# A change to a kernel

A Trainium2 kernel in Tile. Each change is traced through the code before it is run; then its result is given, and at the end why.

## The inputs

From the reference program:

~~~python
D_MODEL = 1024
BATCH = 1
SEQ = 512
DEPTH = 2
HEAD_DIM = 64
N_HEADS = D_MODEL // HEAD_DIM
N_KV_HEADS = 4
GROUP = N_HEADS // N_KV_HEADS
HQ = N_HEADS * HEAD_DIM
HKV = N_KV_HEADS * HEAD_DIM
N_A_LAYERS = DEPTH // 2
N_B_LAYERS = DEPTH - N_A_LAYERS
SWA_WINDOW = 128
Q_BLOCK = 128
N_BRANCH = 3
CMP_LEN = 32
CMP_STRIDE = 16
CMP_HIDDEN = 256
SEL_BLOCK = 64
SEL_TOP = 8
SEL_FORCE_LOCAL = 2
SEL_CHUNK = 32
NSA_WINDOW = 512
NUM_BUCKETS = 32
MAX_DISTANCE = 128
EPS = 1e-6
NEG = -1e30
FORCE_BONUS = 1e6
A_IN = 2 * HQ + 2 * HKV
B_IN = HQ + N_BRANCH * N_HEADS + N_BRANCH * HQ
CHUNK = 64
ML_HEADS = 4
ML_HD = 256
ML_W = ML_HEADS * ML_HD
ML_CONV = 4
GLA_HEADS = 4
GLA_DK = 64
GLA_DV = 128
GLA_WK = GLA_HEADS * GLA_DK
GLA_W = GLA_HEADS * GLA_DV
GLA_RANK = 16
GLA_TAU = 16.0
DSA_HEADS = 4
DSA_HD = 128
DSA_W = DSA_HEADS * DSA_HD
IDX_HEADS = 8
IDX_DIM = 64
TOPK_MAX = 256
REL_BUCKETS = 32
REL_MAX_DIST = 128
D_MIX = ML_W + GLA_W + DSA_W
_drawn_inputs = setup_inputs
def setup_inputs(seed=0):
    out = dict(first_inputs(seed))
    for name, value in second_inputs(seed + 1).items():
        if name != "x":
            out[name + "_2"] = value
    return out
def setup_inputs(seed=0):
    import zlib
    import numpy as np
    out = dict(_drawn_inputs(seed))
    spreads = {}
    factors = {'a_norm': 7.055,
     'a_q_gain': 8.0,
     'a_k_gain': 8.0,
     'kv_norm': 8.0,
     'kv_k_gain': 8.0,
     'cmp_k_pos': 8.0,
     'b_norm': 8.0,
     'b_q_gain': 8.0,
     'ml_conv_b_2': 200.0,
     'ml_b_i_2': 172.282,
     'ml_norm_g_2': 38.416,
     'gla_b_a_2': 64.0,
     'gla_norm_g_2': 56.776,
     'dsa_q_g_2': 64.0,
     'dsa_k_g_2': 64.0,
     'rel_bias_2': 200.0,
     'a_sink': 3.007,
     'cmp_v_pos': 8.0,
     'norm_g_2': 8.0,
     'ml_conv_w_2': 2.81,
     'ml_b_f_2': 2.989,
     'gla_w_a_2': 8.0}
    for name, (base, spread) in spreads.items():
        noise = np.random.default_rng([zlib.crc32(name.encode()), seed]).standard_normal(out[name].shape)
        drawn = base * np.exp(spread * noise) if base else spread * noise
        out[name] = jnp.asarray(drawn.astype(out[name].dtype))
    for name, factor in factors.items():
        out[name] = (out[name] * factor).astype(out[name].dtype)
    return out
~~~

## The kernel

This version passes the check below. Parts that the changes do not touch are left out, as marked.

~~~python
import math
from contextlib import ExitStack
import numpy as np
import concourse.bass as bass
import concourse.tile as tile
from concourse import bacc, mybir
from concourse._compat import with_exitstack
F32 = mybir.dt.float32
F32R = mybir.dt.float32r
I32 = mybir.dt.int32
AF = mybir.ActivationFunctionType
OP = mybir.AluOpType
# ... lines 13 to 16 left out
SEQ = 512
NT = 4
P = 128
NEG = -1e30
# ... lines 21 to 32 left out
def constants():
# ... lines 34 to 45 left out
    c["c_line_b"] = line(bucket_causal(dist), dist < 0, 31)
    c["c_line_d"] = line(bucket_both(-dist), np.zeros(384, bool), 15)
    q, k = np.meshgrid(np.arange(P), np.arange(-8, 8), indexing="ij")
    dc = (q - 16 * k - 31).T.reshape(-1)
    c["c_cmp"] = line(bucket_causal(dc), dc < 0, 31).reshape(33, 16, P)
    kk, qq = np.meshgrid(np.arange(P), np.arange(P), indexing="ij")
    c["c_tri"] = np.where(kk <= qq, 0.0, NEG).astype(np.float32)
# ... lines 53 to 60 left out
class Ctx:
    def __init__(s, ctx, tc, ia, oa):
        s.ctx, s.tc, s.nc, s.ia, s.oa = ctx, tc, tc.nc, ia, oa
# ... lines 64 to 68 left out
        s.tmpp = s.pool("tmp", 4)
        s.small = s.small_x = s.pool("small_x", 2)
        s.dram = ctx.enter_context(tc.tile_pool(name="dram", bufs=1, space=DRAM))
# ... lines 72 to 74 left out
        s.xhi = s.xp.tile([P, 8, SEQ], F32R, name="xhi")
        s.xlo = s.xp.tile([P, 8, SEQ], F32R, name="xlo")
# ... lines 77 to 79 left out
    def pool(s, name, bufs, **kw):
        return s.stack.enter_context(s.tc.tile_pool(name=name, bufs=bufs, reuse_waits="tile", **kw))
    def bank(s, tag, bufs):
        return s.ps.tile([P, 512], F32, name="b_" + tag, tag=tag, bufs=bufs)
    def banks(s, name, t, sc):
        s.PSB = {"g": 2, "t": t, "s": sc, "o": 1}
        s.ps = s.pool(name, 1, space=PSUM)
    def tmp(s, name):
        return s.tmpp.tile([P, 512], F32, name=name, tag="tmp")
# ... lines 89 to 91 left out
    def epage(s):
        return s.tmpp.tile([P, 512], F32, name="E", tag="E", bufs=s.EB)
# ... lines 94 to 103 left out
    def rstd(s, ss, n, width, tag, bufs=2):
        nc = s.nc
        v, h, t = [s.small.tile([P, n], F32, name=f"r{c}", tag=f"r{c}{n}") for c in "vht"]
        nc.vector.tensor_scalar(v, ss, 1.0 / width, EPS, op0=OP.mult, op1=OP.add)
        nc.vector.tensor_scalar(h, ss, -0.5 / width, -0.5 * EPS, op0=OP.mult, op1=OP.add)
        y = s.small.tile([P, n], F32, name="rr", tag=tag, bufs=bufs)
        nc.vector.tensor_scalar(y.bitcast(I32), v.bitcast(I32), -0.5, 1597463007.0, op0=OP.mult, op1=OP.add)
        for _ in range(3):
# ... lines 112 to 115 left out
                nc.vector.tensor_tensor(t, t, h, OP.mult)
            nc.vector.scalar_tensor_tensor(y, t, 1.5, y, op0=OP.add, op1=OP.mult)
        return y
    def bcast_row(s, pool, src, n, name, **kw):
        t = pool.tile([P, n], F32, name=name, **kw)
        s.nc.sync.dma_start(t, bass.AP(tensor=src.tensor, offset=src.offset, ap=[[0, P], [1, n]]))
        return t
    RAW, HI = 3, 5
    def w(s, key):
        if not s.pieces:
            s.prefetch(0, 1)
        while s.coming:
            s.coming.pop(0)[1]()
        name, w = s.pieces
        assert name == key, (name, key)
        n = sum(len(a) // (4 if a[0][2] <= 256 else 2) for a in w)
        s.gone, s.units = 0, s.next_units
        s.prefetch(n, -(-w[0][0][2] // P))
        w = [[(h, l) for h, l, _ in a] for a in w]
# ... lines 135 to 141 stand in the diff
            return
        name, args = s.plan.pop(0)
        s.pieces = name, [[] for _ in args]
        s.next_units = sum(-(-a[3] // P) * a[2] * 3 for a in args)
        free = lambda i: 0 if i < 0 else 1 - (1 - (i + 1) / max(held, 1)) / blocks
        i = 0
        for out, (segs, kt0, nkt, width, *gain) in zip(s.pieces[1], args):
            ku = 4 if width <= 256 else 2
            for u in range(0, nkt, ku):
                load, split = s.piece(out, segs, kt0, u, min(ku, nkt - u), ku, width, *gain)
                if i >= s.RAW:
                    s.coming.insert(-1, (s.coming[-2][0], load))
                else:
                    s.coming.insert(i, (0, load))
                s.coming.append((max(s.EARLY if held else 0, free(i - s.HI + held)), split))
                i += 1
        s.progress(0)
    def progress(s, n):
        s.gone += n
        if s.behind:
            work, every = s.behind
            s.behind_at += n
            while s.behind and s.behind_at >= every:
                s.behind_at -= every
                if next(work, None) is None:
                    s.behind = None
        while s.coming and s.gone >= s.coming[0][0] * s.units:
            s.coming.pop(0)[1]()
    def piece(s, out, segs, kt0, u, n, ku, width, gain=None):
        nc = s.nc
        c = slice(0, width)
        view = lambda t: t.rearrange("p a b -> p (a b)").rearrange("p (k c) -> p k c", k=ku)
        t = []
        def load():
            raw = view(s.wp.tile([P, 2, 512], F32, name="wraw", tag="wraw", bufs=s.RAW))
            t.append(raw)
            if sum(g[2] for g in segs) < width:
                nc.gpsimd.memset(raw[:, :n, c], 0.0)
            for src, col, w, at in segs:
                src2 = src[(kt0 + u) * P:(kt0 + u + n) * P, col:col + w].rearrange("(k p) c -> p k c", p=P)
                nc.sync.dma_start(raw[:, :n, at:at + w], src2)
# ... lines 183 to 189 stand in the diff
                    js = slice(j, j + max(1, h // 2))
                    nc.vector.tensor_tensor(lo[:, js, c], raw[:, js, c], hi[:, js, c].bitcast(F32), OP.subtract)
            else:
                g = gain[:, u:u + n]
                for j in range(n):
                    nc.scalar.activation(hi[:, j, c], raw[:, j, c], AF.Copy, scale=g[:, j:j + 1])
                for j in range(h):
                    nc.vector.scalar_tensor_tensor(lo[:, j, c], raw[:, j, c], g[:, j:j + 1], hi[:, j, c].bitcast(F32), op0=OP.mult, op1=OP.subtract)
                if h < n:
                    nc.gpsimd.tensor_tensor(raw[:, h:n, c], raw[:, h:n, c], g[:, h:, None].to_broadcast([P, n - h, width]), OP.mult)
            for j in range(h, n, max(1, n // 2)):
                js = slice(j, j + max(1, n // 2))
                nc.gpsimd.tensor_tensor(lo[:, js, c], raw[:, js, c], hi[:, js, c].bitcast(F32), OP.subtract)
            for j in range(n):
                out.append((hi[:, j], lo[:, j], width))
        return load, split
    def gemm_n_slices(s, wts, width, evac, lhs=None, toks=range(NT), tag="g"):
        nc = s.nc
        lhs = lhs or (lambda k, t: (s.xhi[:, k, t * P:(t + 1) * P], s.xlo[:, k, t * P:(t + 1) * P]))
        for t in toks:
            ps = s.bk(tag)
            n = len(wts)
            for k, (h, l) in enumerate(wts):
# ... lines 213 to 219 left out
                if k % 4 == 3 or k == n - 1:
                    yield 3 * (k % 4 + 1)
    def gemm_n(s, *args, **kw):
        for _ in s.gemm_n_slices(*args, **kw):
            pass
    def gemm_t_slices(s, wts, cols, evac, tag="g"):
        nc = s.nc
        for c in cols:
            ps = s.bk(tag)
            n = len(wts)
            for k, (h, l) in enumerate(wts):
# ... lines 231 to 236 left out
                if k % 4 == 3:
                    yield 12
    def x_rstd(s, t):
        nc = s.nc
        small, s.small = s.small, s.small_x
        ss = s.small.tile([P, 3], F32, name="ss1", tag="ss1")
        for h in range(2):
            sq = s.tmp("sq")
# ... lines 245 to 247 left out
        s.small = small
        return r
    rows = None
    def gain_rows(s, gain):
        rows = [s.epage() for _ in range(2)]
# ... lines 253 to 255 left out
    def norm_x(s, gain=None):
# ... lines 257 to 259 left out
        for t in range(NT):
            r = s.x_rstd(t)
            for h in range(2):
                xs = s.tmp("xs")
# ... lines 264 to 281 left out
        pt = s.bk("t")
# ... lines 283 to 285 left out
        pt = s.bk("t")
# ... lines 287 to 297 left out
    def toeplitz(s, table33, nh, line, name):
        nc = s.nc
        ln = s.epage()[:33, :384]
        nc.sync.dma_start(ln, s.ia[line])
        d = s.dram.tile([s.COPIES, nh, 384], F32, name=name)
        n = min(s.COPIES, P // nh)
        for c in range(0, s.COPIES, n):
            ps = s.bk("t")
            nc.tensor.matmul(ps[:n * nh, :384], table33[:, :n * nh], ln, start=True, stop=True)
            sb = s.epage()[:n * nh, :384]
            nc.vector.tensor_copy(sb, ps[:n * nh, :384])
            nc.sync.dma_start(d[c:c + n].rearrange("q h u -> (q h) u"), sb)
        return d
    def toeplitz_read(s, out, d, h0, nh):
        w = d.shape[1] * 384
        for h in range(nh):
            s.nc.sync.dma_start(out[:, h], bass.AP(tensor=d.tensor, offset=d.offset + (h0 + h) * 384 + 127,
                                                   ap=[[w - 16, 8], [w - 1, 16], [1, 256]]))
    def table33(s, src, nh, name):
        nc, n = s.nc, min(s.COPIES, P // nh)
        t = s.cst.tile([33, n * nh], F32, name=name)
        nc.sync.dma_start(t[:32, :nh], src)
# ... lines 320 to 337 stand in the diff
        th = s.tmp("th") if th is None else th
        nc.scalar.activation(th[:, :w], ps, AF.Tanh, scale=0.5)
        nc.vector.scalar_tensor_tensor(out, th[:, :w], 1.0, ps, op0=OP.add, op1=OP.mult)
    def sumsq(s, out, src, sq, nh, hd, eng=None):
        nc = s.nc
        sq = s.tmp("sq") if sq is None else sq
        if eng is nc.scalar:
            nc.scalar.activation(sq[:, :nh * hd], src, AF.Square)
        else:
            nc.gpsimd.tensor_tensor(sq[:, :nh * hd], src, src, OP.mult)
        nc.vector.tensor_reduce(out, sq[:, :nh * hd].rearrange("p (h d) -> p h d", d=hd), AX.X, OP.add)
    def q_group(s, wts, wk, out):
        nc = s.nc
        qr = [wk.tile([P, 256], F32, name="qr", tag="qr", bufs=6) for _ in range(NT)]
        qss = s.small.tile([P, NT, 4], F32, name="qss", bufs=2)
        sz = [wk.tile([P, 256], F32, name="sz", tag="sz", bufs=s.SZ) for _ in range(NT)]
        def ev(t, ps):
            nc.scalar.copy(qr[t], ps[:, :256])
            s.silu2(sz[t], ps[:, 256:])
            s.sumsq(qss[:, t], qr[t], None, 4, 64)
        yield from s.gemm_n_slices(wts, 512, ev)
# ... lines 359 to 368 left out
        pt = s.bk("t")
# ... lines 370 to 379 left out
        pt = s.bk("t")
# ... lines 381 to 391 left out
        pt = s.bk(bank)
# ... lines 393 to 403 left out
    def pipeline_slices(s, steps):
        n = len(steps)
        stages = s.STAGES
        for i in range(-2, n + 1):
            for d, f in stages:
                if 0 <= i + d < n:
                    getattr(steps[i + d], f)()
                    if f != "done":
                        yield steps[i + d].work / 3
    def weave(s, main, fill):
# ... lines 414 to 423 left out
        for f in fill:
            for _ in f:
                pass
    def pipeline(s, steps, fill):
# ... lines 428 to 445 left out
        for f in fill:
            for _ in f[3]:
# ... lines 448 to 466 left out
    def w_out_slices(s, ws, lhs):
        nc = s.nc
        for t in range(NT):
            for n in range(2):
                def ev(t, ps):
                    nc.vector.tensor_tensor(s.x[:, t, n * 512:(n + 1) * 512], s.x[:, t, n * 512:(n + 1) * 512], ps, OP.add)
                yield from s.gemm_n_slices(ws[n], 512, ev, lhs=lhs, toks=[t])
    def w_out(s, *args):
        for _ in s.w_out_slices(*args):
# ... lines 476 to 483 left out
def layer_a(s):
    nc, tc, ia = s.nc, s.tc, s.ia
    outer = s.stack
    with ExitStack() as st:
        s.stack = st
        s.banks("ps_a", 3, 2)
        s.small = s.pool("small_a", 6)
        lp = s.pool("a1", 1)
        wk = s.wk = s.pool("a2", 2)
        s.norm_x(ia["a_norm"][0])
        gq = s.bcast_row(lp, ia["a_q_gain"], 64, "gq")
        gk = s.bcast_row(lp, ia["a_k_gain"], 64, "gk")
        gqk = lp.tile([P, 64], F32, name="gqk")
        nc.vector.scalar_tensor_tensor(gqk, gq, 0.125, gk, op0=OP.mult, op1=OP.mult)
        sink = s.bcast_row(lp, ia["a_sink"], 16, "sink")
        nsink = lp.tile([P, 16], F32, name="nsink")
        nc.vector.tensor_scalar(nsink, sink, -1.0, None, op0=OP.mult)
        kT = lp.tile([P, 4, 2, SEQ], F32R, name="kT")
        v = lp.tile([P, NT, 256], F32, name="v")
        wts = s.w("kv")
        kr = [wk.tile([P, 256], F32, name="kr", tag="qr", bufs=6) for _ in range(NT)]
        kss = s.small.tile([P, NT, 4], F32, name="kss", tag="qss", bufs=2)
# ... lines 506 to 513 left out
        line = s.toeplitz(s.rel33, 16, "c_line_a", "line_a")
        s.load_gains()
        def project(g):
            wts = s.w(f"q{g}")
            out = []
            yield from s.q_group(wts, wk, out)
# ... lines 520 to 523 left out
        class Step:
# ... lines 525 to 531 left out
            def scores(self):
                g, n, k0, bias = self.g, self.n, self.k0, self.bias
                gs = slice(4 * g, 4 * g + 4)
                mx = s.small.tile([P, 4], F32, name="mx")
                nm = s.small.tile([P, 4], F32, name="nm")
                sm = s.small.tile([P, 4], F32, name="sm")
                self.rd = rd = s.small.tile([P, 4], F32, name="rd")
                self.E = E = [s.epage().rearrange("p (a n) -> p a n", a=2) for _ in range(2)]
                for pr in range(2):
# ... lines 541 to 546 left out
                    for a in range(2):
                        h = 2 * pr + a
                        nc.vector.tensor_tensor_reduce(E[pr][:, a, :n], Sv[:, a, :n], bias[:, h, 256 - n:], 1.0, -3e38, OP.add, OP.max, mx[:, h:h + 1])
# ... lines 550 to 563 left out
                    for a in range(2):
                        for b in range(nb):
                            nc.tensor.transpose(pt[:, (a * nb + b) * P:(a * nb + b + 1) * P], E[pr][:, a, b * P:(b + 1) * P], s.ident)
                    PT = s.ppage()
                    nc.vector.tensor_copy(PT[:, :2 * n], pt[:, :2 * n])
                    for a in range(2):
                        h = 2 * pr + a
                        for b in range(nb):
                            nc.tensor.matmul(po[:, h * 64:(h + 1) * 64], PT[:, (a * nb + b) * P:(a * nb + b + 1) * P],
                                             v[:, k0 // P + b, g * 64:(g + 1) * 64], start=b == 0, stop=b == nb - 1)
                self.og = og = s.opage()
                nc.vector.scalar_tensor_tensor(og.rearrange("p (h d) -> p h d", d=64), po.rearrange("p (h d) -> p h d", d=64), 0.5,
                                               self.rd[:, :, None].to_broadcast([P, 4, 64]), op0=OP.mult, op1=OP.mult)
                nc.gpsimd.tensor_tensor(og, og, self.sz[self.t], OP.mult)
            def done(self):
                if self.t == 0:
                    outs[self.g] = [wk.tile([P, 2, SEQ], F32R, name=f"oT{i}", bufs=3) for i in range(2)]
                s.to_T(self.og, outs[self.g], slice(self.t * P, (self.t + 1) * P))
        def out(g):
# ... lines 583 to 596 stand in the diff
def compress(s, wk, R, w1, w2, posT):
    nc = s.nc
    parts, wts = {}, {}
    for k in (0, 2, 8, 10, 4, 6, 12, 14):
        raw = s.ppage().rearrange("p (k c) -> p k c", k=2)
        nc.sync.dma_start(raw, w1[k * P:(k + 2) * P].rearrange("(k p) c -> p k c", p=P))
        for j in range(2):
            hl = s.tmpp.tile([P, 2, 256], F32R, name="w1s", tag="E", bufs=s.EB)
            nc.scalar.activation(hl[:, 0], raw[:, j], AF.Copy)
            nc.vector.tensor_tensor(hl[:, 1], raw[:, j], hl[:, 0].bitcast(F32), OP.subtract)
            wts[k + j] = hl[:, 0], hl[:, 1]
    for half in range(2):
        pt = s.bk("s")
        for j in range(4):
            nc.tensor.transpose(pt[:, j * P:(j + 1) * P], R[half][:, j * P:(j + 1) * P], s.ident)
        pt3 = pt.rearrange("p (j n) -> p j n", j=4)
        for k0, sh in ((0, 0), (8, 1)):
            kk = k0 + 4 * half
            uv = wk.tile([P, 2, 4, P], F32R, name="uv", tag="bias", bufs=2)
            for j in range(4):
# ... lines 617 to 633 left out
    pt = s.bk("s")
# ... lines 635 to 642 left out
    ia, gkv = s.ia, s.gains[:, :8]
# ... lines 644 to 652 left out
def layer_b(s):
    nc, tc, ia = s.nc, s.tc, s.ia
    outer = s.stack
    with ExitStack() as st:
        s.stack = st
        s.banks("ps_b", 3, 2)
        s.small = s.pool("small_b", 4)
        if not s.gains_known:
            s.load_gains()
        lp = s.pool("b1", 1)
        wk = s.pool("b2", 2)
        s.norm_x()
        gq = s.bcast_row(lp, ia["b_q_gain"], 64, "gq")
        gk = s.bcast_row(lp, ia["kv_k_gain"], 192, "gk")
        nc.vector.scalar_tensor_tensor(gk.rearrange("p (b d) -> p b d", d=64), gk.rearrange("p (b d) -> p b d", d=64), 0.125,
                                       gq[:, None, :].to_broadcast([P, 3, 64]), op0=OP.mult, op1=OP.mult)
        kvd = s.dram.tile([2, SEQ, 256], F32, name="kvd")
        kT = [lp.tile([P, 4, SEQ], F32R, name=f"kT{b}") for b in range(2)]
        v = [lp.tile([P, NT, 256], F32, name=f"v{b}") for b in range(2)]
        VBD = lp.tile([P, 4, 4, 64], F32, name="VBD")
        kcT = lp.tile([P, P], F32R, name="kcT")
        cb, line = s.cb, s.line_b
        gt = lp.tile([P, NT, 48], F32, name="gt")
# ... lines 676 to 678 left out
        pt = s.bk("t")
        nc.tensor.transpose(pt[:, :32], pos, s.ident[:32, :32])
        posT = lp.tile([P, 32], F32, name="posT")
        nc.vector.tensor_copy(posT, pt[:, :32])
        wts = s.w("kvc")
        def ev_c(t, ps):
            pg = s.tmp("kvc")
# ... lines 686 to 688 left out
        def rescale(t):
            ts = slice(t * P, (t + 1) * P)
            for k in range(0, 8, 4):
                ks = slice(k, k + 4)
                hi, lo = s.xhi[:, ks, ts], s.xlo[:, ks, ts]
                f = s.tmp("rescale").rearrange("p (k n) -> p k n", k=4)
# ... lines 695 to 698 left out
        def branch(b, after=None):
            wts = s.w(f"kv{b}")
            kr = [wk.tile([P, 256], F32, name="kr", tag="qr", bufs=6) for _ in range(NT)]
            kss = s.small.tile([P, NT, 4], F32, name="kss", tag="qss", bufs=2)
# ... lines 703 to 717 left out
        for b in range(2):
            R = [wk.tile([P, 8 * 64], F32, name=f"R{b}{i}", tag="oT2", bufs=s.OT2) for i in range(2)]
            for i in range(2):
                for h in range(4):
                    nc.sync.dma_start(R[i][h * 32:(h + 1) * 32].rearrange("p (l d) -> p l d", d=64),
                                      bass.AP(tensor=kvd.tensor, offset=kvd.offset + (b * SEQ + 8 * i) * 256 + h * 64,
                                              ap=[[16 * 256, 32], [256, 8], [1, 64]]))
            Rt.append(R)
# ... lines 726 to 729 left out
        kc = lp.tile([P, 64], F32, name="kc")
        nc.scalar.activation(kc, pc[:, :64], AF.Copy, scale=0.5)
        css = s.small.tile([P, 1], F32, name="css")
# ... lines 733 to 738 left out
        for g in range(4):
            hT4 = s.epage()[:, :256].rearrange("p (j a c) -> p j a c", j=2, a=4)
# ... lines 741 to 748 left out
        def project_q(g):
            wts = s.w(f"q{g}")
            out = []
            yield from s.q_group(wts, wk, out)
# ... lines 753 to 756 left out
        def project_z(g):
            wts = s.w(f"z{g}")
            def ev(t, ps):
                for b in range(2):
                    sz = wk.tile([P, 256], F32, name="sz", tag="sz", bufs=s.SZ)
                    s.silu2(sz, ps[:, 256 * b:256 * b + 256])
                    groups[g][1][b + 1].append(sz)
            yield from s.gemm_n_slices(wts, 512, ev)
        groups, outs = {}, {}
        for _ in project_q(0):
# ... lines 767 to 773 left out
        gts = s.tmp("gts")
        nc.scalar.activation(gts[:48], pg[:48], AF.Tanh, scale=0.5)
        pt = s.bk("t")
# ... lines 777 to 797 left out
        class Compressed:
            def __init__(self, bl):
                self.bl, self.work = bl, 1.5
            def queries(self):
                self.bl.qT = s.q_packs2(groups[self.bl.g][0], self.bl.t, wk)
            def scores(self):
# ... lines 804 to 810 left out
                self.E = E = s.epage()[:, :128].rearrange("p (h c) -> p h c", h=4)
# ... lines 812 to 818 left out
                mx = s.small.tile([P, 4], F32, name="mxc")
                self.den = den = s.small.tile([P, 4], F32, name="denc")
# ... lines 821 to 834 left out
        class Pair:
            def __init__(self, bl, b, pr):
                self.bl, self.b, self.pr, self.work = bl, b, pr, 1 + bl.t
            def queries(self):
                pass
            def scores(self):
# ... lines 841 to 846 left out
                if self.pr == 0:
                    bl.sm = s.small.tile([P, 2, 4], F32, name="sm")
                sm = bl.sm
                self.sm = sm
                mx = s.small.tile([P, 2, 2], F32, name="mx")
                nm = s.small.tile([P, 2], F32, name="nm")
                self.E = []
                for a in range(2):
# ... lines 855 to 858 left out
                    E = s.epage()
                    self.E.append(E)
                    nc.vector.tensor_tensor_reduce(E[:, far:n], S[:, far:n], bias[:, h, 256 - near:], 1.0, -3e38, OP.add, OP.max, mx[:, 0, a:a + 1])
# ... lines 862 to 886 left out
                        nc.tensor.matmul(bl.po[:, h * 64:(h + 1) * 64], PT[:, k * P:(k + 1) * P], v[b][:, k, g * 64:(g + 1) * 64],
                                         start=k == 0, stop=k == t)
                if self.pr:
                    sm = self.sm
                    if t > 1:
                        nc.vector.tensor_tensor(sm[:, 0], sm[:, 0], sm[:, 1], OP.add)
                    bl.gate(bl.po, sm[:, 0], b + 1)
            def done(self):
                bl = self.bl
                if self.b and self.pr:
                    o = wk.tile([P, 2, 2, P], F32R, name="oT", tag="oT2", bufs=s.OT2)
                    outs[bl.g, bl.t] = o
                    s.to_T(bl.acc, (o[:, 0], o[:, 1]), slice(0, P))
        steps = []
        for g in range(4):
            for t in range(NT):
                bl = Block(g, t)
                steps += [Compressed(bl)] + [Pair(bl, b, pr) for b in range(2) for pr in range(2)]
        def out(g):
# ... lines 906 to 914 stand in the diff
O_MQ, O_MK, O_MV, O_MO, O_MZ, O_MI, O_MF = 0, 1024, 2048, 3072, 4096, 5120, 5124
O_GQ, O_GK, O_GV, O_GA, O_GR = 5128, 5384, 5640, 6152, 6168
O_DQ, O_DK, O_DV, O_DZ, O_IQ, O_IK, O_IW = 6680, 7192, 7704, 8216, 8728, 9240, 9304
R_I, R_A, R_F, R_W = 64, 68, 96, 100
def logsig(s, out, src, bias, wk, rows):
    nc = s.nc
    a = s.tmp("ls")[rows]
    nc.scalar.activation(a, src, AF.Abs, bias=bias)
    nc.scalar.activation(a, a, AF.Exp, scale=-1.0)
    nc.scalar.activation(a, a, AF.Ln, bias=1.0)
    nc.vector.tensor_scalar(out, src, bias, 0.0, op0=OP.add, op1=OP.min)
    nc.vector.tensor_tensor(out, out, a, OP.subtract)
def plan_c(s, L):
    w_in, w_o = s.ia["w_in_2"][L], s.ia["w_out_2"][L]
    def win(*segs):
        out, at = [], 0
        for c, w in segs:
            out.append((w_in, c, w, at))
            at += w
        return [(out, 0, 8, at)]
    W = {"narrow": [([(w_in, O_IK, 64, 0), (w_in, O_MI, 4, R_I), (w_in, O_GA, 16, R_A), (w_in, O_MF, 4, R_F), (w_in, O_IW, 8, R_W)], 0, 8, 128)],
         "index": win((O_IQ, 512))}
    for i in range(2):
        W[f"gv{i}"] = win((O_GV + 256 * i, 256), (O_GR + 256 * i, 256))
        W[f"gq{i}"] = win((O_GQ + P * i, P), (O_GK + P * i, P))
        W[f"go{i}"] = s.out_plan(w_o, 8 + 2 * i)
        W[f"dq{i}"] = win((O_DQ + 256 * i, 256), (O_DK + 256 * i, 256))
        W[f"dv{i}"] = win((O_DV + 256 * i, 256), (O_DZ + 256 * i, 256))
        W[f"do{i}"] = s.out_plan(w_o, 12 + 2 * i)
        W[f"mv{2 * i}"] = win((O_MV + 512 * i, 512))
    for i in range(4):
        W[f"mq{i}"] = win((O_MQ + 256 * i, 256), (O_MK + 256 * i, 256))
        W[f"mo{i}"] = win((O_MO + 256 * i, 256), (O_MZ + 256 * i, 256))
        W[f"mw{i}"] = s.out_plan(w_o, 2 * i)
    order = []
    for what, t in all_events():
        if what not in ("attend", "top_keys", "keys_known"):
            order += WEIGHTS[t[0]][what](t[1]) if t else [what]
    return [(n, W[n]) for n in order]
WEIGHTS = {"g": {"early": lambda i: [f"gv{i}"], "project": lambda i: [f"gq{i}"], "finish": lambda i: [f"go{i}"]},
           "m": {"early": lambda i: [] if i % 2 else [f"mv{i}"], "project": lambda i: [f"mq{i}"], "gates": lambda i: [f"mo{i}"], "finish": lambda i: [f"mw{i}"]},
# ... lines 956 to 964 stand in the diff
def events():
    def one(e):
        what, _, t = e.partition(" ")
        return what, int(t) if t.isdigit() else (t[0], int(t[1])) if t else None
    for e in EVENTS.replace("\n", " ").split(","):
        main, _, fill = e.partition("/")
        yield one(main.strip()), [one(f.strip()) for f in fill.split("+") if f.strip()]
def all_events():
    for e, fill in events():
        yield e
        yield from fill
def layer_c(s, L):
    nc, tc, ia = s.nc, s.tc, s.ia
    outer = s.stack
    with ExitStack() as st:
        s.stack = st
        s.banks(f"ps_c{L}", 2, 3)
# ... lines 982 to 988 stand in the diff
        k = type("K", (), {})()
        k.L, k.lp = L, lp
        k.pen = s.dram.tile([SEQ, SEQ], F32, name=f"pen{L}")
        tasks = {(n, i): c(s, k, i) for n, c, m in (("g", Gla, 2), ("m", Mlstm, 4), ("d", Dsa, 2)) for i in range(m)}
        common = {"narrow": narrow, "index": index_scores, "top_keys": top_keys}
        run = lambda e: getattr(tasks[e[1]], e[0])() if e[1] else common[e[0]](s, k)
        for e, fill in events():
            if e in ROWS:
                tasks["m", ROWS[e]].row()
            if e[0] == "top_keys":
                s.behind = top_keys(s, k), e[1]
            elif e[0] == "keys_known":
                for _ in s.behind[0] if s.behind else []:
                    pass
                s.behind = None
            else:
                s.weave(run(e), [(UNITS[f[0], f[1][0]], run(f)) for f in fill])
    s.stack = outer
def narrow(s, k):
    nc, ia, L, lp = s.nc, s.ia, k.L, k.lp
    k.vec = vec = lp.tile([P, 82], F32, name="vec")
    rows = s.tmp("rows")
    for j in range(4):
        nc.sync.dma_start(rows[16 * j:16 * j + 16, :P], ia["ml_conv_w_2"][L, j].rearrange("(c p) -> c p", p=P))
    nc.sync.dma_start(rows[64:80, :P], ia["ml_conv_b_2"][L].rearrange("(c p) -> c p", p=P))
    nc.sync.dma_start(rows[80:82, :P], ia["gla_b_a_2"][L].rearrange("(c p) -> c p", p=P))
    pt = s.bk("t")
    nc.tensor.transpose(pt[:, :82], rows[:82, :P], s.ident[:82, :82])
    nc.vector.tensor_copy(vec, pt[:, :82])
    bif = lp.tile([P, 1], F32, name="bif")
    nc.sync.dma_start(bif[R_I:R_I + 4], ia["ml_b_i_2"][L].rearrange("(c p) -> c p", p=1))
    nc.sync.dma_start(bif[R_F:R_F + 4], ia["ml_b_f_2"][L].rearrange("(c p) -> c p", p=1))
    k.misc = misc = lp.tile([P, SEQ], F32, name="misc")
    k.wa = lp.tile([P, 256], F32, name="wa")
    nc.vector.memset(k.wa, 0.0)
    nc.sync.dma_start(k.wa[R_A:R_A + 16], ia["gla_w_a_2"][L])
    wts = s.w("narrow")
    k.ik = s.role(2, [2, SEQ], F32R, "ik")
    def ev_m(c, ps):
        nc.scalar.copy(misc, ps)
        s.split_evac(ps[:64], k.ik[:64, 0], k.ik[:64, 1])
# ... lines 1030 to 1036 stand in the diff
    nc.vector.tensor_tensor_scan(F[fr], s.ones[fr].to_broadcast([4, SEQ]), lf[fr], 0.0, OP.mult, OP.add)
    nc.vector.tensor_copy(lf[ir], F[fr])
    nc.vector.scalar_tensor_tensor(misc[ir], misc[ir], bif[ir], lf[ir], op0=OP.add, op1=OP.subtract)
    nc.vector.tensor_tensor_scan(nG[ir], s.ones[ir].to_broadcast([4, SEQ]), misc[ir], 0.0, OP.mult, OP.max)
    nc.vector.tensor_tensor(lf[ir], lf[ir], nG[ir], OP.add)
    nc.vector.tensor_scalar(misc[fr], lf[ir], -1.0, 85.0, op0=OP.mult, op1=OP.min)
    nc.vector.tensor_scalar(nG[ir], nG[ir], -1.0, None, op0=OP.mult)
    k.nGd = s.dram.tile([4, SEQ], F32, name=f"nGd{L}")
    nc.sync.dma_start(k.nGd, nG[ir])
    mT = lp.tile([P, NT, 64], F32, name="mT")
    pt = s.bk("t")
    for t in range(NT):
        nc.tensor.transpose(pt[:, t * P:(t + 1) * P], misc[:, t * P:(t + 1) * P], s.ident)
    nc.vector.tensor_copy(mT, pt.rearrange("p (t c) -> p t c", t=NT)[:, :, 64:])
    k.en = lp.tile([P, NT, 4], F32, name="en")
    nc.scalar.activation(k.en, mT[:, :, R_F - 64:R_F - 60], AF.Exp)
    k.gN = mT[:, :, 0:4]
    k.iwa = iwa = lp.tile([P, NT, 8], F32, name="iwa")
    k.iws = iws = lp.tile([P, NT, 8], F32, name="iws")
    iw = mT[:, :, R_W - 64:R_W - 56]
    nc.vector.scalar_tensor_tensor(iwa, iw, -1.0, iw, op0=OP.mult, op1=OP.max)
    nc.vector.tensor_scalar(iwa, iwa, 8.0 ** -0.5 / 8.0, None, op0=OP.mult)
    nc.vector.tensor_scalar(iws, iw, 0.0, 2.0, op0=OP.is_ge, op1=OP.mult)
    nc.vector.tensor_scalar(iws, iws, -1.0, None, op0=OP.add)
def index_scores(s, k):
    nc = s.nc
    ik, iwa, iws = k.ik, k.iwa, k.iws
    wts = s.w("index")
    sc2 = [s.role(3 + i, [2, SEQ], F32, f"sc{i}") for i in range(2)]
    sc = [sc2[t // 2][:, t % 2] for t in range(NT)]
    def ev(c, ps):
        iq = s.role(c % 2, [2, SEQ], F32R, "iq")
        s.split_evac(ps, iq[:, 0], iq[:, 1])
        for t in range(NT):
            n = (t + 1) * P
            S = [s.bk("s") for _ in range(2)]
            for m, (i, j) in enumerate(((0, 0), (0, 1), (1, 0))):
                for hh in range(2):
                    r = slice(64 * hh, 64 * hh + 64)
                    nc.tensor.matmul(S[hh][:, :n], iq[r, i, t * P:(t + 1) * P], ik[r, j, :n], start=m == 0, stop=m == 2)
            for hh in range(2):
                h = 2 * c + hh
                rl = s.epage()
                nc.scalar.activation(rl[:, :n], S[hh][:, :n], AF.Relu, scale=iwa[:, t, h:h + 1])
                if h == 0:
                    nc.vector.tensor_scalar(sc[t][:, :n], rl[:, :n], iws[:, t, h:h + 1], None, op0=OP.mult)
                else:
                    nc.vector.scalar_tensor_tensor(sc[t][:, :n], rl[:, :n], iws[:, t, h:h + 1], sc[t][:, :n], op0=OP.mult, op1=OP.add)
    yield from s.gemm_t_slices(wts, range(4), ev)
    k.sc = sc
def top_keys(s, k):
    nc, sc = s.nc, k.sc
# ... lines 1089 to 1108 stand in the diff
    def early(self):
        s, k, c = self.s, self.k, self.c
        nc, ia = s.nc, s.ia
        self.v = v = s.role(3, [NT, 256], F32, "gv")
        self.sz = sz = s.role(4, [NT, 256], F32, "gsz")
        gain = s.bcast_row(k.lp, ia["gla_norm_g_2"][k.L, 256 * c:256 * c + 256], 256, "ggain", tag="gain", bufs=2)
        wts = s.w(f"gv{c}")
        def ev(t, ps):
            nc.scalar.copy(v[:, t], ps[:, :256])
            s.silu2(sz[:, t], ps[:, 256:])
            nc.gpsimd.tensor_tensor(sz[:, t], sz[:, t], gain, OP.mult)
        yield from s.gemm_n_slices(wts, 512, ev)
    def project(self):
        s, k, c = self.s, self.k, self.c
        nc = s.nc
        qk = s.role(0, [2, SEQ], F32, "gqk")
        self.q, self.k_ = qk[:, 0], qk[:, 1]
        self.b = b = s.role(1, [SEQ], F32, "gb")
        pa = s.bk("g")
        nc.tensor.matmul(pa, k.wa[:, c * P:(c + 1) * P], k.misc, start=True, stop=True)
        la = s.tmp("la")
# ... lines 1130 to 1137 left out
        yield from s.gemm_t_slices(wts, range(2), ev)
    def attend(self):
# ... lines 1140 to 1145 left out
        for lv in range(7):
# ... lines 1147 to 1149 left out
            e = s.epage()
            mid = view(b)[:, :, 0, half - 1:half].to_broadcast([P, SEQ // (2 * half), half])
# ... lines 1152 to 1166 left out
            yield 0.06
        qk = s.tmp("gqk")
        nc.gpsimd.tensor_tensor(qk, q, kk, OP.mult)
        dg = s.small.tile([P, NT, 2], F32, name="gdg")
# ... lines 1171 to 1176 left out
        ss = s.small.tile([P, NT, 2], F32, name="gss")
        qhs, kNs = St[:, 2], St[:, 3]
        nc.gpsimd.memset(St[:, 0:2], 0.0)
        self.oT = oT = [s.role(8 + i, [2, SEQ], F32R, f"goT{i}") for i in range(2)]
        for i in range(NT):
# ... lines 1182 to 1193 left out
            if i < NT - 1:
# ... lines 1195 to 1205 left out
                dc = s.small.tile([P, 1], F32, name="gdc")
# ... lines 1207 to 1218 left out
            yield 0.13
# ... lines 1220 to 1224 left out
    def finish(self):
        oT = self.oT
        yield from self.s.w_out_slices(self.s.w(f"go{self.c}"), lambda k, t: (oT[0][:, k, t * P:(t + 1) * P], oT[1][:, k, t * P:(t + 1) * P]))
class Mlstm:
    def __init__(self, s, k, h):
        self.s, self.k, self.h = s, k, h
    def early(self):
# ... lines 1232 to 1236 left out
        vs = [s.role(6, [NT, 257], F32, "mv") for _ in range(2)]
# ... lines 1238 to 1244 left out
        yield from s.gemm_n_slices(wts, 512, ev)
    def project(self):
# ... lines 1247 to 1249 left out
        self.T = T = [[s.role(2 * n + i, [2, SEQ], F32R, f"mT{n}{i}") for i in range(2)] for n in range(2)]
        def ev_c(c, ps):
            ct = 2 * h + c % 2 + 8 * (c // 2)
            y = s.tmp("my")
            nc.scalar.activation(y, ps, AF.Identity, scale=vec[:, 48 + ct:49 + ct], bias=vec[:, 64 + ct:65 + ct])
            for j in (1, 2, 3):
                w = vec[:, 16 * (3 - j) + ct:16 * (3 - j) + ct + 1]
                nc.vector.scalar_tensor_tensor(y[:, j:], ps[:, :SEQ - j], w, y[:, j:], op0=OP.mult, op1=OP.add)
            th = s.tmp("mth")
# ... lines 1259 to 1263 left out
        yield from s.gemm_t_slices(wts, range(4), ev_c)
    def row(self):
        s, k, h = self.s, self.k, self.h
        self.gb = s.role(5, [SEQ + 256], F32, "mgb")
        s.nc.sync.dma_start(self.gb[:, :SEQ], bass.AP(tensor=k.nGd.tensor, offset=k.nGd.offset + h * SEQ, ap=[[0, P], [1, SEQ]]))
    def attend(self):
# ... lines 1270 to 1273 left out
        At = [A[:, 0:512], A[:, 512:896], gb[:, SEQ:], A[:, 896:]]
        (qh, ql), (kh, kl) = self.T
        for sb in range(NT):
            n = SEQ - sb * P
# ... lines 1278 to 1283 left out
            W = s.epage()
# ... lines 1285 to 1287 left out
            if n > P:
                nc.scalar.activation(W[:, P:n], gb[:, (sb + 1) * P:SEQ], AF.Exp, bias=g)
            nc.vector.scalar_tensor_tensor(At[sb], S[:, :n], 1.0 / 64.0, W[:, :n], op0=OP.mult, op1=OP.mult)
            yield 0.15
        self.O = O = s.role(7, [NT, 256], F32, "mO")
        self.rd = rd = s.small.tile([P, NT], F32, name="mrd")
        for t in range(NT):
# ... lines 1295 to 1300 left out
            yield 0.1
        nc.vector.reciprocal(rd, rd)
    def gates(self):
        s, k, h, O, rd = self.s, self.k, self.h, self.O, self.rd
        nc, ia = s.nc, s.ia
        wts = s.w(f"mo{h}")
        gain = s.bcast_row(k.lp, ia["ml_norm_g_2"][k.L, 256 * h:256 * h + 256], 256, "mgain", tag="gain", bufs=2)
        self.oT = oT = [s.role(8 + i, [2, SEQ], F32R, f"moT{i}") for i in range(2)]
        def ev(t, ps):
            th = s.tmp("mtho")
# ... lines 1311 to 1317 left out
        ss = s.small.tile([P, NT], F32, name="mss")
        yield from s.gemm_n_slices(wts, 512, ev)
# ... lines 1320 to 1324 left out
    def finish(self):
        s, h, oT = self.s, self.h, self.oT
        yield from s.w_out_slices(s.w(f"mw{h}"), lambda k, t: (oT[0][:, k, t * P:(t + 1) * P], oT[1][:, k, t * P:(t + 1) * P]))
class Dsa:
    def __init__(self, s, k, p):
        self.s, self.k, self.p = s, k, p
    def early(self):
        s, k, p = self.s, self.k, self.p
        nc, ia = s.nc, s.ia
        if p == 0:
            gq = s.bcast_row(k.lp, ia["dsa_q_g_2"][k.L], P, "dgq")
            k.dgk = s.bcast_row(k.lp, ia["dsa_k_g_2"][k.L], P, "dgk")
            nc.vector.scalar_tensor_tensor(k.dgk, k.dgk, P ** -0.5, gq, op0=OP.mult, op1=OP.mult)
        wts = s.w(f"dq{p}")
        self.qT = qT = [s.role(i, [2, SEQ], F32R, f"dq{i}") for i in range(2)]
        self.kT = kT = [s.role(2 + i, [2, SEQ], F32R, f"dk{i}") for i in range(2)]
        def ev_qk(t, ps):
            x = s.tmp("dqk")
            nc.scalar.copy(x, ps)
            ss = s.small.tile([P, 4], F32, name="dss")
# ... lines 1345 to 1351 left out
        yield from s.gemm_n_slices(wts, 512, ev_qk)
    def project(self):
# ... lines 1354 to 1361 left out
        yield from s.gemm_n_slices(wts, 512, ev_vz)
        self.bias = k.lp.tile([P, 2, 256], F32, name="dbias")
        s.toeplitz_read(self.bias, s.line_d, 2 * p, 2)
    def attend(self):
        s = self.s
        self.oT = [s.role(8 + i, [2, SEQ], F32R, f"doT{i}") for i in range(2)]
        self.pbs = s.role(5, [2, 2, 256], F32, "dpb")
        yield from s.pipeline_slices([DsaBlock(self, t) for t in range(NT)])
    def finish(self):
        oT = self.oT
        yield from self.s.w_out_slices(self.s.w(f"do{self.p}"), lambda k, t: (oT[0][:, k, t * P:(t + 1) * P], oT[1][:, k, t * P:(t + 1) * P]))
class DsaBlock:
    def __init__(self, d, t):
        self.d, self.t, self.work = d, t, (1 + t) / 10
# ... lines 1376 to 1379 left out
    def scores(self):
# ... lines 1381 to 1385 left out
        pen = s.pens.tile([P, SEQ], F32, name="pen")
        nc.sync.dma_start(pen[:, :n], d.k.pen[ts, :n])
        pb = d.pbs[:, t % 2]
        nc.gpsimd.tensor_tensor(pb[:, :, 256 - near:], d.bias[:, :, 256 - near:], pen[:, None, far:n].to_broadcast([P, 2, near]), OP.add)
        self.sm = sm = s.small.tile([P, 2], F32, name="dsm")
        self.E = []
        for j in range(2):
# ... lines 1393 to 1396 left out
            E = s.epage()
            self.E.append(E)
            mx = s.small.tile([P, 2], F32, name="dmx")
            nm = s.small.tile([P, 1], F32, name="dnm")
            nc.vector.tensor_tensor_reduce(E[:, far:n], S[:, far:n], pb[:, j, 256 - near:], 1.0, -3e38, OP.add, OP.max, mx[:, 0:1])
            if far:
                nc.vector.tensor_tensor_reduce(E[:, :far], S[:, :far], pen[:, :far], 1.0, -3e38, OP.add, OP.max, mx[:, 1:2])
# ... lines 1404 to 1427 left out
def consts_c(s):
    nc, ia = s.nc, s.ia
# ... lines 1430 to 1432 left out
    m = s.epage()[:, :448].rearrange("p (l t) -> p l t", l=7).bitcast(I32)
    nc.sync.dma_start(m, ia["c_gmask"])
    nc.gpsimd.tensor_copy(s.gmask, m)
    s.heads2 = s.cstc.tile([P, 2], F32, name="heads2")
    nc.vector.memset(s.heads2, 0.0)
    nc.vector.memset(s.heads2[:64, 0:1], 1.0)
    nc.vector.memset(s.heads2[64:, 1:2], 1.0)
    s.ones = s.cstc.tile([P, 1], F32, name="ones")
    nc.vector.memset(s.ones, 1.0)
@with_exitstack
def tile_stack(ctx, tc, *aps):
    nc = tc.nc
    ia = dict(zip(_NAMES, aps))
    out = aps[-1]
    s = Ctx(ctx, tc, ia, None)
    xt = lambda a: a[0].rearrange("(t p) d -> p t d", p=P)
    nc.sync.dma_start(s.x[:, 0], xt(ia["x"])[:, 0])
    s.rows = s.gain_rows(ia["a_norm"][0])
    s.plan = plan_a(s) + plan_b(s) + plan_c(s, 0) + plan_c(s, 1)
    s.prefetch(0, 1)
# ... lines 1453 to 1461 stand in the diff
        nc.sync.dma_start(xt(out)[:, t], s.x[:, t])
_INS = ["x", "rel_table", "a_norm", "a_w_in", "a_q_gain", "a_k_gain", "a_sink", "a_w_out", "kv_norm", "kv_w",
        "kv_k_gain", "cmp_k_pos", "cmp_k_w1", "cmp_k_w2", "cmp_v_pos", "cmp_v_w1", "cmp_v_w2", "b_norm", "b_w_in",
        "b_q_gain", "b_w_out", "norm_g_2", "w_in_2", "ml_conv_w_2", "ml_conv_b_2", "ml_b_i_2", "ml_b_f_2",
        "ml_norm_g_2", "gla_w_a_2", "gla_b_a_2", "gla_norm_g_2", "dsa_q_g_2", "dsa_k_g_2", "w_out_2", "rel_bias_2"]
_NAMES = _INS + list(CONSTS)
def kernel(**inputs):
    from concourse.bass_utils import run_bass_kernel_spmd
    arrays = {n: np.ascontiguousarray(np.asarray(inputs[n])) for n in _INS}
    arrays.update(CONSTS)
    nc = bacc.Bacc("TRN2", target_bir_lowering=False, num_devices=1)
    ins = [nc.dram_tensor(f"in_{n}_dram", list(arrays[n].shape), mybir.dt.from_np(arrays[n].dtype), kind="ExternalInput").ap()
           for n in _NAMES]
    out = nc.dram_tensor("out_0_dram", [1, SEQ, D], F32, kind="ExternalOutput").ap()
    with tile.TileContext(nc, schedule_with_timeline_sim=True) as tc:
        tile_stack(tc, *ins, out)
    res = run_bass_kernel_spmd(nc, [{f"in_{n}_dram": arrays[n] for n in _NAMES}], core_ids=[0])
    return np.asarray(res.results[0]["out_0_dram"])
~~~

## The check

Each version is built for the chip and then run in the instruction-level simulator with its race detector on. The run must end, and the outputs must be finite and agree with the reference within bounds. A version can fail by a data race, a semaphore race, a deadlock, NaN or inf, wrong values, a read of memory that it has not written, or a refusal by the build. The simulator fills memory that was never written with NaN and refuses most reads of bytes that still belong to an earlier tile. Tile gives a tile its slot at its first write; tiles of one tag take their slots in the order in which the code first writes them, while other ready work may be reordered; a deadlock over slots is found when the kernel is built.

## Change 1, to the kernel above

~~~diff
--- before.py
+++ after.py
@@ -135,7 +135,7 @@
         return w if len(w) > 1 else w[0]
     behind, behind_at = None, 0
     pieces, coming, EARLY = None, [], 0.3
-    pool_lo = False
+    dve_lo = 0.5
     def prefetch(s, held, blocks):
         s.pieces, s.coming = None, []
         if not s.plan:
@@ -183,7 +183,7 @@
         def split():
             raw = t[0]
             hi, lo = [view(s.wp.tile([P, 2, 512], F32R, name=n, tag=n, bufs=s.HI)) for n in ("whi", "wlo")]
-            h = 0 if s.pool_lo else n
+            h = int(n * s.dve_lo)
             if gain is None:
                 nc.scalar.activation(hi[:, :n, c], raw[:, :n, c], AF.Copy)
                 for j in range(0, h, max(1, h // 2)):
@@ -320,18 +320,21 @@
         nc.vector.memset(t[32:33], NEG)
         nc.vector.tensor_copy(t[:32, nh:].rearrange("p (n h) -> p n h", h=nh), t[:32, None, :nh].to_broadcast([32, n - 1, nh]))
         return t
-    def later_biases(s):
-        nc = s.nc
-        s.line_b = s.toeplitz(s.rel33, 16, "c_line_b", "line_b")
-        s.line_d = s.toeplitz(s.table33(s.ia["rel_bias_2"], 4, "rel33d"), 4, "c_line_d", "line_d")
+    def cmp_table(s):
+        oc = [s.epage()[:33].rearrange("p (a b) -> p a b", a=4) for _ in range(4)]
+        for c in range(4):
+            s.nc.sync.dma_start(oc[c], s.ia["c_cmp"][:, 4 * c:4 * c + 4])
+        return oc
+    def later_biases(s, oc):
+        nc = s.nc
         s.cb = s.cst.tile([P, 16, 16], F32, name="cb")
         pt = s.bk("t")
         for c in range(0, 16, 4):
-            oc = s.epage()[:33].rearrange("p (a b) -> p a b", a=4)
-            nc.sync.dma_start(oc, s.ia["c_cmp"][:, c:c + 4])
             for j in range(4):
-                nc.tensor.matmul(pt[:, (c + j) * 16:(c + j + 1) * 16], oc[:, j], s.rel33[:, :16], start=True, stop=True)
+                nc.tensor.matmul(pt[:, (c + j) * 16:(c + j + 1) * 16], oc[c // 4][:, j], s.rel33[:, :16], start=True, stop=True)
         nc.vector.tensor_copy(s.cb, pt[:, :256].rearrange("p (c h) -> p h c", h=16))
+        s.line_b = s.toeplitz(s.rel33, 16, "c_line_b", "line_b")
+        s.line_d = s.toeplitz(s.rel33d, 4, "c_line_d", "line_d")
     def silu2(s, out, ps, th=None):
         nc = s.nc
         w = ps.shape[-1]
@@ -583,14 +586,15 @@
             oT = outs[g]
             yield from s.w_out_slices(s.w(f"o{g}"), lambda k, t: (oT[0][:, k, t * P:(t + 1) * P], oT[1][:, k, t * P:(t + 1) * P]))
         groups, outs = {}, {}
+        oc = s.cmp_table()
         for _ in project(0):
             pass
-        s.later_biases()
+        s.later_biases(oc)
         what = {"q": (96, project), "o": (48, out)}
-        s.pool_lo = True
+        s.dve_lo = 0
         s.pipeline([Step(g, t) for g in range(4) for t in range(NT)],
                    [(a, b, what[n[0]][0], what[n[0]][1](int(n[1]))) for n, a, b in FILL_A])
-        s.pool_lo = False
+        s.dve_lo = 0.5
         for _ in out(3):
             pass
     s.stack = outer
@@ -906,9 +910,9 @@
             yield from s.w_out_slices(s.w(f"o{g}"), lambda k, t: (outs[g, t][:, 0, k], outs[g, t][:, 1, k]))
         what = {"z": (96, project_z), "q": (96, project_q), "o": (48, out)}
         fill = [(a, b, what[n[0]][0], what[n[0]][1](int(n[1]))) for n, a, b in FILL_B]
-        s.pool_lo = True
+        s.dve_lo = 0
         s.pipeline(steps, fill)
-        s.pool_lo = False
+        s.dve_lo = 0.5
         for _ in out(3):
             pass
     s.stack = outer
@@ -956,9 +960,9 @@
            "d": {"early": lambda i: [f"dq{i}"], "project": lambda i: [f"dv{i}"], "finish": lambda i: [f"do{i}"]}}
 UNITS = {("early", "g"): 96, ("project", "g"): 48, ("finish", "g"): 48, ("early", "m"): 96, ("project", "m"): 96, ("gates", "m"): 96, ("finish", "m"): 48,
          ("early", "d"): 96, ("project", "d"): 96, ("finish", "d"): 48}
-EVENTS = """early m0, narrow, index, project m0, attend m0, gates m0, project g0, top_keys 6, early g0, finish m0,
-            attend g0 / project g1, project m2, keys_known, early g1, project d0, attend g1 / early m1 + finish g0,
-            project m1, attend m1, early d0, finish g1, gates m1, attend d0, early d1, finish m1, early m2, finish d0,
+EVENTS = """early m0, narrow, index, project m0, attend m0, gates m0, project g0, top_keys 16, early g0, finish m0,
+            attend g0 / project g1, project m2, early g1, project d0, attend g1 / early m1 + finish g0,
+            project m1, attend m1, early d0, finish g1, gates m1, keys_known, attend d0, early d1, finish m1, early m2, finish d0,
             attend m2 / project m3, early m3, gates m2, project d1, attend m3, finish m2, attend d1, gates m3,
             finish d1, finish m3"""
 ROWS = {("project", ("m", 0)): 0, ("project", ("m", 1)): 1, ("finish", ("d", 0)): 2, ("project", ("d", 1)): 3}
@@ -982,7 +986,7 @@
         s.small = s.pool(f"small_c{L}", 4)
         lp = s.pool(f"c{L}", 1)
         s.rp = s.pool(f"r{L}", 2)
-        s.pens = s.pool(f"pens{L}", 2)
+        s.pens = s.pool(f"pens{L}", 3)
         s.norm_x(ia["norm_g_2"][L])
         if L == 0:
             consts_c(s)
@@ -1030,7 +1034,7 @@
         nc.scalar.activation(k.ik[64:], k.ik[:64].bitcast(F32), AF.Copy)
     yield from s.gemm_t_slices(wts, [0], ev_m)
     fr, ir = slice(R_F, R_F + 4), slice(R_I, R_I + 4)
-    k.nG = nG = lp.tile([P, SEQ], F32, name="nG")
+    nG = s.tmp("nG")
     lf = s.tmp("lf")
     F = s.tmp("F")
     logsig(s, lf[fr], misc[fr], bif[fr], None, fr)
@@ -1089,20 +1093,24 @@
     nc.vector.memset(sc[0][:, :P], 0.0)
     nc.vector.memset(sc[0][:64, 64:P], NEG)
     nc.sync.dma_start(k.pen[0:P, 0:P], sc[0][:, :P])
+    work = []
     for t in range(1, NT):
         n = (t + 1) * P
         nc.vector.memset(sc[t][:64, n - 64:n], -3.0e38)
-        w = s.pens.tile([P, SEQ], F32, name="topw", tag="pen")
-        cur = sc[t][:, :n]
-        for _ in range(16):
-            m8 = s.small.tile([P, 8], F32, name="m8")
-            nc.vector.max(m8, cur)
-            nc.vector.match_replace(w[:, :n], m8, cur, -3.3e38)
-            cur = w[:, :n]
-            yield (t + 1) / 144
-        nc.vector.tensor_tensor(w[:, :n], w[:, :n], sc[t][:, :n], OP.is_ge)
-        nc.gpsimd.tensor_scalar(w[:, :n], w[:, :n], NEG, None, op0=OP.mult)
-        nc.sync.dma_start(k.pen[t * P:(t + 1) * P, :n], w[:, :n])
+        work.append((t, s.pens.tile([P, SEQ], F32, name="topw", tag="pen")[:, :n], sc[t][:, :n]))
+    def best8(w, cur):
+        m8 = s.small.tile([P, 8], F32, name="m8")
+        nc.vector.max(m8, cur)
+        nc.vector.match_replace(w, m8, cur, -3.3e38)
+    for t, w, cur in work:
+        best8(w, cur)
+        yield 1
+    for t, w, _ in work:
+        for _ in range(15):
+            best8(w, w)
+            yield 1
+        nc.vector.tensor_scalar(w, w, -3.2e38, NEG, op0=OP.is_ge, op1=OP.mult)
+        nc.sync.dma_start(k.pen[t * P:(t + 1) * P, :(t + 1) * P], w)
 class Gla:
     def __init__(self, s, k, c):
         self.s, self.k, self.c = s, k, c
@@ -1453,9 +1461,11 @@
     for t in range(1, NT):
         nc.sync.dma_start(s.x[:, t], xt(ia["x"])[:, t])
     s.rel33 = s.table33(ia["rel_table"], 16, "rel33")
+    s.rel33d = s.table33(ia["rel_bias_2"], 4, "rel33d")
     layer_a(s)
     layer_b(s)
     s.cstc = s.pool("cstc", 1)
+    s.dve_lo = 1
     for L in range(2):
         layer_c(s, L)
     for t in range(NT):
~~~

### Trace

1. Hunks in order.
 - `pool_lo` becomes `dve_lo = 0.5`.
 - `split` takes `h = int(n * s.dve_lo)`, which touches whi, wlo and wraw.
 - `cmp_table` holds four "E" pages; `later_biases(oc)` does cb first, then line_b and line_d.
 - layer_a loads `oc` before `project(0)` and sets `dve_lo` to 0 and back.
 - layer_b makes the same switch.
 - EVENTS: `top_keys 16`, and `keys_known` moves to just before `attend d0`.
 - The pens pool goes from 2 to 3 slots.
 - `nG` moves from lp to `s.tmp`.
 - `top_keys` holds three w tiles, with a first round over all three and then 15 rounds on each.
 - `rel33d` is built in tile_stack, and `dve_lo = 1` is set before layer_c.

2. Does `split` cover every j exactly once? The piece size n is at most 4 (width up to 256) or 2.
 - Value 0.5, n=4: h=2. The vector loop is `range(0, 2, 1)` with one-row slices 0 and 1. The pool loop is `range(2, 4, 2)`, slice 2:4. Complete, no overlap.
 - Value 0.5, n=2: h=1. Vector 0:1, pool `range(1, 2, 1)` gives 1:2.
 - n=3: h=1. Vector 0:1, pool rows 1 and 2. n=1: h=0, pool row 0.
 - Value 0, n=4: h=0. Pool slices 0:2 and 2:4. Value 1, n=4: h=4. Vector slices 0:2 and 2:4, and the pool range is empty.
 No slice runs past n, and every lo row is written before `out.append` hands it on.

3. The gain arm at a mixed h. For n=4, h=2, ScalarE writes four hi rows from raw. VectorE writes lo 0 and 1 as raw·g − hi. Pool executes `raw[:, h:n, c]` times `g[:, h:, None].to_broadcast([P, n - h, width])`, shape [128, 2, width] on both sides, then subtracts hi. The question is whether the in-place product overtakes ScalarE's reads of raw rows 2 and 3. Those reads precede it in the code on a tracked tile, so the write waits for them. The VectorE rows 0:h are not rescaled, so the gain is not applied twice. Pool's second instruction reads partitions that the same core wrote: the GPSIMD page of the Trainium skill gives core k its own 16 partitions, and its cross-core stale case does not arise. All operands are SBUF, so Pool's lack of PSUM access does not matter.

4. Does some printed line still read `pool_lo`? The printed readers and setters are all replaced: `split`, layer_a and layer_b. The attribute is read when `split` runs, and the class default 0.5 covers the first prefetch.

5. `cmp_table`. `s.epage()[:33]` is [33, 512], rearranged to [33, 4, 128]. The source `c_cmp[:, 4c:4c+4]` comes from `reshape(33, 16, P)`, so it is [33, 4, 128]. Reads: for c=0, 4, 8, 12, `oc[c // 4][:, j]` uses pages 0, 1, 2, 3 with j 0..3. Column c+j of the table matches the old order, and the output columns (c+j)·16 end at 256. Each lhsT is [33, 128] against `s.rel33[:, :16]`, so only the 33 loaded partitions are read.

6. Can four held "E" pages deadlock `project(0)`? The value EB is left out. Between the loads and their readers, the printed code runs `q_group`, whose printed lines use wk, small, tmp and banks, and `s.w`, which uses wp; none of these takes an E page. The tails of `project` and `q_group` are left out. Afterwards the cb matmuls come first in `later_biases` and release all four pages before `toeplitz` asks for ln and sb. If the old order had been kept, toeplitz would have competed with held pages. It was not kept, so the demand closes. Pages left by the line_a toeplitz have readers earlier in the code.

7. PSUM in `later_biases`: pt from `bk("t")` is filled by 16 single matmuls and copied to cb before toeplitz takes more "t" banks, so pt is held no longer than before.

8. `rel33d`: does a second table in cst evict rel33? The old code built rel33d in `later_biases` and then read rel33 for cb afterwards, so the two already lived together under distinct names. `table33` reads `rel_bias_2` from `ia` and is now called before layer_a. Its bytes exist when `toeplitz(s.rel33d, 4, ...)` runs.

9. `nG` as a tmp page. First writes in narrow, in order: ls (inside logsig), lf, F, nG. With 4 "tmp" slots and `rows` finished after the transpose and its copy, all four fit at once. Narrow has no fill, and `behind` is not set until later. Rows 64..67 of nG are written by the scan, then read by the add, negated, and sent to nGd, so no unwritten row is read. The later printed reader, `Mlstm.row`, takes k.nGd and not k.nG. Space: nG leaves lp (2 KiB per partition) and pens gains one slot of 2 KiB, so the sum is unchanged.

10. `top_keys` slots. The three tiles are only named in the `work` loop. First writes come in `for t, w, cur in work: best8(w, cur)`, in order t=1, 2, 3. Three tiles are in three slots and nothing else takes "pen" until DsaBlock, so no wait forms. With the old two slots the third first write would have waited on a store emitted later; `pens{L}` with 3 removes that.

11. Values. Round one: max over sc, match_replace into all of w[:, :n], n = 256, 384, 512. Then 15 rounds in place, as `cur = w` already did, give 16·8 = 128 keys as before. The final `w >= -3.2e38` is 0 for replaced entries (−3.3e38) and 1 for real scores and for the −3.0e38 mask. Multiplied by NEG, that gives −1e30 or a zero. The old test `w >= sc` marked the same entries. Both constants are within fp32. The op is single-source in SBUF on VectorE with immediates, so it is legal. For t=3 the store is 512 wide on both sides.

12. sc lifetime against roles 3 and 4. `early g0` starts with sc in one slot of each role; gv and gsz take roles 3 and 4. At 16 units per step, the sc reads fall at 16, 32 and 48 of its 96 units. The old code read sc in all 48 steps and again in the compare, at 6 units, so past 280 units. The release now comes earlier. Moving `keys_known` past `early g1` might seem to hold sc across the next gsz, but after step three no line reads sc, so that closes.

13. Does any Dsa read precede the mask? `pen[:, :n]` is loaded from `d.k.pen` in `scores`, reached first in `attend d0`. `keys_known` drains whatever is left of the generator, if anything, just before it, so the last store is emitted by then. `early d0` and `project d0` in their printed lines touch qT, kT, v and bias, not pen. A yield of 1 is not None, so `progress` does not drop the generator early. `plan_c` skips `top_keys` and `keys_known`, so the weight order is unchanged. Layer 1 gets its own pools and `k.pen`.

14. Weighing. No printed line gives a wrong index, a missing writer or a slot cycle. The riskiest new access is the set of four E pages held across `project(0)`, closed in the printed code by the cb matmuls standing ahead of both toeplitz calls; EB and some of `project` are unseen. Next is the late `keys_known`, closed by its place before `attend d0`. The forecast is a pass.

Verdict before the run: it passes the check (chance of passing: 87 in 100).

### Result

The version passed the check. It also gave the right result on a Trainium2 chip.

## Why change 1 passed

A near version produced NaN or inf:

~~~text
NonfiniteError: pen0_9152 has 32768 nan elements, 100%
~~~

From that version to this one:

~~~diff
--- before.py
+++ after.py
@@ -1105,9 +1105,9 @@
     for t, w, cur in work:
         best8(w, cur)
-        yield
+        yield 1
     for t, w, _ in work:
         for _ in range(15):
             best8(w, w)
-            yield
+            yield 1
         nc.vector.tensor_scalar(w, w, -3.2e38, NEG, op0=OP.is_ge, op1=OP.mult)
         nc.sync.dma_start(k.pen[t * P:(t + 1) * P, :(t + 1) * P], w)
~~~

The easiest place to break is the rewritten generator in `top_keys`. `progress` ends background work with `if next(work, None) is None: s.behind = None`, so a bare `yield`, whose value is None, looks the same as an exhausted generator. This version writes `yield 1`, which keeps it alive. `progress` calls it until it ends, and `keys_known` would drain any rest through `for _ in s.behind[0] if s.behind else []` before `attend d0` reads `d.k.pen`. The rule comes from the code.

The near version differs only in its two yields. Its first `next` stores `k.pen[0:P, 0:P]`, runs one `best8` and yields None. `progress` clears `s.behind`, `keys_known` finds nothing to drain, and the later `k.pen` stores are never emitted. The DsaBlock read for t=1 is `d.k.pen[ts, :n]`, with 128 rows and n = 256: 128·256 = 32768, the count in the message, 100% NaN, and `pen0` is the name given to `k.pen` at L=0. That this read is the t=1 one is likely, since the message names only the tensor and the lines that set `ts` and `n` are left out.

The earlier kernel was protected by its `yield (t + 1) / 144`, also never None.

The trace in hindsight. The forecast was right, and step 13 decided it: "A yield of 1 is not None".

Step 12 has two false counts. "The old code read sc in all 48 steps": it read sc in the first of each 16 rounds, since `cur = w[:, :n]` follows, and in the compare. "the sc reads fall at 16, 32 and 48": with `progress` called in steps of 3 units, `every` = 16 is met at 18, 33 and 48 in layer 0. Its conclusion that no line reads sc after the third step holds.

Step 6 rested on left-out lines (EB, the tail of `project`), and step 12 on unseen role slots. The run settles both doubts: no deadlock was found and values agreed.

To carry over. When a generator is driven by `next(work, None) is None`, check that every yield gives a value other than None, and that by the later drain the generator has either run to its end or is still held, before trusting stores placed after its first yield.
